# A change to a kernel

A Trainium2 kernel in Tile. Each change is traced through the code before it is run; then its result is given, and at the end why.

## The inputs

From the reference program:

~~~python
D_MODEL = 1024
BATCH = 1
SEQ = 256
DEPTH = 2
DEC_BATCH = 8
DEC_SEQ = 8
PAST_LEN = 2048
PAGE_SIZE = 128
N_META = 16
GLA_HEADS = 4
GLA_DK = D_MODEL // 2 // GLA_HEADS
GLA_DV = D_MODEL // GLA_HEADS
GLA_KEY = GLA_HEADS * GLA_DK
GLA_VAL = GLA_HEADS * GLA_DV
GATE_RANK = 16
GATE_TAU = 16.0
CHUNK = 64
CONV_CH = D_MODEL
CONV_WIDTH = 31
D_FF = 2816
EPS = 1e-6
SPLITS = (GLA_KEY, GLA_KEY, GLA_VAL, GLA_VAL, GATE_RANK, 2 * CONV_CH, D_MODEL, D_MODEL)
D_IN = GLA_KEY * 2 + GLA_VAL * 2 + GATE_RANK + 2 * CONV_CH + 2 * D_MODEL
kernel_name = "gla_conformer_conv_macaron_decode_step"
_first_inputs = setup_inputs
_narrow_inputs = setup_inputs
~~~

The reference program's inputs, by name, type and shape:

~~~text
x_prompt: float32 [1, 256, 1024]
x_sample: float32 [8, 8, 1024]
state_gla: float32 [2, 8, 4, 128, 256]
cache_conv: float32 [2, 8, 30, 1024]
meta_tokens: float32 [16, 1024]
norm_ffn1: float32 [2, 1024]
w_ffn1_gate: float32 [2, 1024, 2816]
w_ffn1_up: float32 [2, 1024, 2816]
w_ffn1_down: float32 [2, 2816, 1024]
norm_mix: float32 [2, 1024]
w_in: float32 [2, 1024, 7184]
w_decay_up: float32 [2, 16, 512]
b_decay: float32 [2, 512]
gla_norm: float32 [2, 1024]
w_dw: float32 [2, 31, 1024]
b_dw: float32 [2, 1024]
conv_norm: float32 [2, 1024]
w_pw: float32 [2, 1024, 1024]
w_out: float32 [2, 1024, 1024]
norm_ffn2: float32 [2, 1024]
w_ffn2_gate: float32 [2, 1024, 2816]
w_ffn2_up: float32 [2, 1024, 2816]
w_ffn2_down: float32 [2, 2816, 1024]
norm_final: float32 [1024]
~~~

## The kernel

This version passes the check below. Parts that the changes do not touch are left out, as marked.

~~~python
from contextlib import ExitStack
import numpy as np
import concourse.bass as bass
import concourse.tile as tile
from concourse import mybir
from concourse._compat import with_exitstack
F32 = mybir.dt.float32
F32R = mybir.dt.float32r
U32 = mybir.dt.uint32
AF = mybir.ActivationFunctionType
ALU = mybir.AluOpType
D = 1024
KB = D // 128
DEPTH = 2
META = 16
SEQ = 256
NS = 8
LS = 8
NSAMP = NS * LS
T = SEQ + NSAMP + META
TY = SEQ + NSAMP
TP = 384
PROMPT = META + SEQ
FF = 2816
FB = FF // 128
HEADS = 4
DK = 128
DV = 256
RANK = 16
TAPS = 31
HIST = TAPS - 1
EPS = 1e-6
TAU = 16.0
UP = HIST + PROMPT
US = HIST + LS
UW = UP + NS * US
CHUNK = 128
HALF = CHUNK // 2
NCH = SEQ // CHUNK
O_Q, O_K, O_V, O_G, O_LR = 0, 512, 1024, 2048, 3072
O_A = O_LR + RANK
O_GA = O_A + D
O_MA = O_GA + D
O_MB = O_MA + D
V_F1, V_MIX, V_GLA, V_CN, V_F2, V_BDW = 0, 16, 32, 48, 64, 80
V_FIN = 96
V_DW = 104
NV = V_DW + DEPTH * KB * TAPS
C_ID = 0
C_SEQ = 128
C_CUM = C_SEQ + NS
TAIL = NSAMP + META
N_CUM = 2 * CHUNK + 2 * TAIL
NC_CONST = C_CUM + N_CUM
V_WIDTH = (352, 344, 344)
V_OFF = (0, 336, 680)
# ... lines 57 to 74 left out
DN_CUT = (0, 6, 11, 17, 22)
def piece_shape(kind, i):
    if kind == "dn":
        return DN_CUT[i % 4 + 1] - DN_CUT[i % 4], 128
    if kind == "v":
        return KB // 4, V_WIDTH[i // 4]
    return KB, 128
class Clocked:
    def __init__(self, eng, add):
        self.eng = eng
        self.add = add
    def __getattr__(self, name):
        fn = getattr(self.eng, name)
        def call(*args, **kw):
            out = kw["out"] if "out" in kw else args[0]
            n = 1
            for x in out.shape[1:]:
                n *= x
            self.add(n * {"reciprocal": 6.25}.get(name, 1.04) + 110.0)
            return fn(*args, **kw)
        return call
@with_exitstack
def trunk_kernel(ctx, tc, wts, x_in, vecs, consts, masks, wdecay, cache, state,
                 y_out, sp_out, ss_out, u_out):
    nc = tc.nc
    PE, ACT, POOL, SP = nc.tensor, nc.scalar, nc.gpsimd, nc.sync
    clock = {"pe": 0.0, "dve": 0.0}
    def dve_time(t):
        clock["dve"] += t
    DVE = Clocked(nc.vector, dve_time)
    def mm(out, a, b, start, stop):
        n = 1
        for x in b.shape[1:]:
            n *= x
        clock["pe"] += (n / 2.4 + 2.5) * (4 if b.dtype == F32 else 1)
        PE.matmul(out, a, b, start=start, stop=stop)
    cst = ctx.enter_context(tc.tile_pool(name="cst", bufs=1))
    wpool = ctx.enter_context(tc.tile_pool(name="wts", bufs=2))
    tmp = ctx.enter_context(tc.tile_pool(name="tmp", bufs=2))
    psum = ctx.enter_context(tc.tile_pool(name="psum", bufs=4, space=bass.MemoryType.PSUM))
    h = cst.tile([128, KB, T], F32, name="h")
    xh = cst.tile([128, KB, TP], F32R, name="xh")
    xl = cst.tile([128, KB, TP], F32R, name="xl")
    u = cst.tile([128, KB, UW], F32, name="u")
    vec = cst.tile([128, NV], F32, name="vec")
    con = cst.tile([128, NC_CONST], F32, name="con")
    msk = cst.tile([128, 3 * 128], U32, name="msk")
    ones_d = cst.tile([128, 128], F32, name="ones_d")
    ones_v = cst.tile([128, 128], F32, name="ones_v")
    eps = cst.tile([128, 1], F32, name="eps")
    one = cst.tile([128, 1], F32, name="one")
    scratch = cst.tile([128, 1], F32, name="scratch")
    probs = [cst.tile([128, 3, 128], F32, name=f"probs{i}") for i in range(2)]
    ident = con[:, C_ID:C_ID + 128]
    seqm = con[:, C_SEQ:C_SEQ + NS]
    def vcol(base, l, b, n=KB):
        return vec[:, base + l * n + b:base + l * n + b + 1]
    def bank(name, tag="mm", bufs=4):
        return psum.tile([128, 512], F32, tag=tag, name=name, bufs=bufs)
    def row(name, bufs=2, dt=F32):
        return tmp.tile([128, T], dt, tag=name, name=name, bufs=bufs)
    def grp(g):
        return slice(g * 128, (g + 1) * 128)
    class Weights:
        RAW = 4
        SPLIT = 5
        LEAD = 3
        def __init__(self):
            self.plan = weight_plan()
            self.raw = {}
            self.hl = {}
            self.loaded = 0
            self.split_to = 0
            self.at = -1
            self.off = [0]
            for kind, _, _, i in self.plan:
                nk, nw = piece_shape(kind, i)
                self.off.append(self.off[-1] + 128 * nk * nw)
        def load(self, upto):
            while self.loaded <= min(upto, len(self.plan) - 1):
                i = self.loaded
                nk, nw = piece_shape(self.plan[i][0], self.plan[i][3])
                t = wpool.tile([128, 1024], F32, tag="raw", name=f"raw{i}", bufs=self.RAW)
                SP.dma_start(t[:, :nk * nw], wts[self.off[i]:self.off[i + 1]].rearrange("(p c) -> p c", p=128))
                self.raw[i] = t
                self.loaded += 1
        def split(self, upto):
            while self.split_to <= min(upto, len(self.plan) - 1):
                i = self.split_to
                kind = self.plan[i][0]
                nk, nw = piece_shape(kind, self.plan[i][3])
                self.load(i)
                raw = self.raw.pop(i)[:, :nk * nw]
                wh = wpool.tile([128, 1024], F32R, tag="wh", name=f"wh{i}", bufs=self.SPLIT)
                wl = wpool.tile([128, 1024], F32R, tag="wl", name=f"wl{i}", bufs=self.SPLIT)
                ACT.copy(wh[:, :nk * nw], raw)
                eng = DVE if kind in ("gu", "dn", "out") else POOL
                eng.tensor_tensor(out=wl[:, :nk * nw], in0=raw, in1=wh[:, :nk * nw].bitcast(F32), op=ALU.subtract)
                self.hl[i] = [t[:, :nk * nw].rearrange("p (k c) -> p k c", k=nk) for t in (wh, wl)]
                self.split_to += 1
        def use(self, kind):
            self.at += 1
            i = self.at
            assert self.plan[i][0] == kind, (self.plan[i], kind)
            self.split(i + self.LEAD)
            self.load(self.split_to + self.RAW - 1)
            return self.hl.pop(i)
    W = Weights()
    tasks = []
    filler = [None]
    def fill():
        if filler[0] is not None and clock["dve"] + 7000.0 < clock["pe"]:
            if next(filler[0], 0) == 0:
                filler[0] = None
    def tick():
        task = tasks.pop(0) if tasks else None
        if task is not None:
            task()
        fill()
    def mm3(out, w, a, k, start, stop, n, wk=None):
        wk = k if wk is None else wk
        wh, wl = w[0][:, wk], w[1][:, wk]
        ah, al = a[0][:, k, 0:n], a[1][:, k, 0:n]
        mm(out[:, 0:n], wh, ah, start, False)
        mm(out[:, 0:n], wh, al, False, False)
        mm(out[:, 0:n], wl, ah, False, stop)
    X = (xh, xl)
    def proj(out, w, a, n=T):
        for k in range(KB):
            mm3(out, w, a, k, k == 0, k == KB - 1, n)
            tick()
    def proj_pair(o0, o1, w0, w1, a, n=T, ready=KB - 1):
        for o, w in ((o0, w0), (o1, w1)):
            for k in range(ready):
                mm3(o, w, a, k, k == 0, False, n)
        for k in range(ready, KB):
            for o, w in ((o0, w0), (o1, w1)):
                mm3(o, w, a, k, False, k == KB - 1, n)
    class Norm:
        def __init__(self):
            self.sum = None
            self.last = None
        def add(self, src, n=T, eng=POOL):
            if self.sum is None:
                self.sum = tmp.tile([128, TP], F32, tag="ssum", name="ssum", bufs=2)
                POOL.memset(self.sum[:, n:TP], 0.0)
                ACT.activation(self.sum[:, 0:n], src, AF.Square)
            else:
                sq = row("sq", bufs=2)
                ACT.activation(sq[:, 0:n], src, AF.Square)
                eng.tensor_tensor(out=self.sum[:, 0:n], in0=self.sum[:, 0:n], in1=sq[:, 0:n], op=ALU.add)
        def rstd(self, ones, n=T):
            return self.inverse(self.mean_sqrt(ones, n), n)
        def add_last(self, src, n=T):
            self.last = row("sq", bufs=2)
            ACT.activation(self.last[:, 0:n], src, AF.Square)
        def mean_sqrt(self, ones, n=T):
            ps = bank("nrm", "aux", 2)
            mm(ps[:, 0:n], ones, self.sum[:, 0:n], True, self.last is None)
            if self.last is not None:
                mm(ps[:, 0:n], ones, self.last[:, 0:n], False, True)
            sd = row("sd", bufs=1)
            ACT.activation(sd[:, 0:n], ps[:, 0:n], AF.Sqrt, bias=eps)
            return sd
        def inverse(self, sd, n=T):
            r = row("rstd", bufs=2)
            DVE.reciprocal(r[:, 0:n], sd[:, 0:n])
            return r
    def emit_x(b, gcol, norm, n=T, add=True):
        src = h[:, b, 0:n]
        ACT.activation(xh[:, b, 0:n], src, AF.Identity, scale=gcol)
        DVE.scalar_tensor_tensor(out=xl[:, b, 0:n], in0=src, scalar=gcol, in1=xh[:, b, 0:n].bitcast(F32),
                                 op0=ALU.mult, op1=ALU.subtract)
        if add:
            norm.add(src, n)
    def ffn(norm, next_block, n=T, ready=KB - 1, aside=None):
        rstd = None
        with tc.tile_pool(name="ffn", bufs=1, reuse_waits="tile") as fp:
            ah = fp.tile([128, FB, T], F32R, name="act_hi")
            al = fp.tile([128, FB, T], F32R, name="act_lo")
# ... lines 255 to 287 left out
    def u_sample(b):
        return u[:, b, UP:UW].rearrange("p (s w) -> p s w", s=NS)
    def mixer(l, norm, next_block):
        last = l == DEPTH - 1
# ... lines 292 to 295 left out
        mp = mx.enter_context(tc.tile_pool(name="mix", bufs=1, reuse_waits="tile"))
        gp = gl.enter_context(tc.tile_pool(name="gla", bufs=1, reuse_waits="tile"))
        kp = kx.enter_context(tc.tile_pool(name="key", bufs=1, reuse_waits="tile"))
        lah = mp.tile([128, 3, 512], F32R, tag="wg", name="lah")
        lal = mp.tile([128, 3, 512], F32R, tag="sb", name="lal")
        qt = gp.tile([128, HEADS, T], F32, name="qt")
        kt = gp.tile([128, HEADS, TP], F32, name="kt")
        kuT = gp.tile([128, 4, HEADS * DK], F32, name="kuT")
        v = gp.tile([128, 3, HEADS * DV], F32, name="v")
        dec = gp.tile([128, HEADS, 2 * NCH + NS], F32, name="dec")
        rT = gp.tile([128, 3], F32, name="rT")
        alr = kp.tile([128, TP], F32R, name="alr")
        wds = kp.tile([128, 512], F32R, name="wds")
        wdec = kp.tile([128, 512], F32, tag="la", name="wdec", bufs=3)
        wdr = kp.tile([128, 512], F32R, tag="la", name="wdr", bufs=3)
        lr = kp.tile([128, 3, RANK], F32, name="lr")
        la = {}
        cum = kp.tile([128, N_CUM], F32R, name="cum")
        lrs = kp.tile([128, 3, 128], F32, name="lrs")
        ku = kp.tile([128, HEADS, TP], F32, name="ku")
# ... lines 316 to 318 left out
        POOL.memset(lrs, 0.0)
        for c in (RANK, 64 + RANK):
            POOL.memset(lrs[:, :, c:c + 1], 1.0)
        ACT.copy(cum, con[:, C_CUM:])
        ACT.copy(wds[0:64], wdec[0:64])
        ACT.copy(wdr[64:128], wdec[64:128])
        POOL.tensor_tensor(out=wds[64:128], in0=wdec[64:128], in1=wdr[64:128].bitcast(F32), op=ALU.subtract)
        POOL.memset(kuT[0:64, 3], 0.0)
        cnorm = Norm()
        ready = [0]
        def conv_gen():
            for b in range(KB):
                while b >= ready[0]:
                    yield 1
                acc = bank("acc", "cv", 1)
                acs = bank("acs", "cs", 1)
                us = u_sample(b)
                accs = acs[:, 0:NSAMP].rearrange("p (s w) -> p s w", s=NS)
                for i in range(TAPS):
                    wcol = vec[:, V_DW + (l * KB + b) * TAPS + i:V_DW + (l * KB + b) * TAPS + i + 1]
                    for o, src in ((acc[:, skip:PROMPT], u[:, b, skip + i:PROMPT + i]), (accs, us[:, :, i:i + LS])):
                        if i == 0:
                            DVE.tensor_scalar(out=o, in0=src, scalar1=wcol, scalar2=vcol(V_BDW, l, b),
                                              op0=ALU.mult, op1=ALU.add)
                        else:
                            DVE.scalar_tensor_tensor(out=o, in0=src, scalar=wcol, in1=o, op0=ALU.mult, op1=ALU.add)
                    if i == TAPS - 1:
                        ACT.copy(u[:, b, 0:SEQ], acc[:, META:PROMPT])
                        ACT.copy(u[:, b, SEQ:TY], acs[:, 0:NSAMP])
                        if not last:
                            ACT.copy(u[:, b, TY:T], acc[:, 0:META])
                        cnorm.add(u[:, b, 0:n], n)
                    yield 1
        conv = conv_gen()
        def decay_lr():
            for c in (0, 64):
                ACT.copy(lrs[:, :, c:c + RANK].bitcast(F32R), lr)
            POOL.tensor_tensor(out=lrs[:, :, 32:32 + RANK], in0=lr, in1=lrs[:, :, 0:RANK], op=ALU.subtract)
        def decay_alr():
            pt = bank("plr", "aux", 2)
            for g in range(3):
                PE.transpose(pt[:, grp(g)], lrs[:, g], ident)
                clock["pe"] += 108.0
            ACT.copy(alr, pt[:, :TP])
        pz = {}
        def decay_z(g):
            pz[g] = bank("pz", *(("aux", 2) if g < 2 else ("mm", 4)))
            mm(pz[g], alr[:, grp(g)], wds, True, True)
            la[g] = kp.tile([128, 512], F32, tag="la", name="la", bufs=3)
            ACT.activation(la[g], pz[g], AF.Abs)
        def decay_exp():
            for g in range(3):
                ACT.activation(la[g], la[g], AF.Exp, scale=-1.0)
        def decay_ln():
            for g in range(3):
                ACT.activation(la[g], la[g], AF.Ln, bias=one)
        def decay_min(g):
            DVE.scalar_tensor_tensor(out=la[g], in0=pz[g], scalar=0.0, in1=la[g], op0=ALU.min, op1=ALU.subtract)
        def decay_split(g):
            ACT.copy(lah[:, g], la[g])
            POOL.tensor_tensor(out=lal[:, g], in0=la[g], in1=lah[:, g].bitcast(F32), op=ALU.subtract)
        def cumulate(out, hd, g):
            hs = slice(hd * DK, (hd + 1) * DK)
            m = cum[:, 0:2 * CHUNK] if g < NCH else cum[:, 2 * CHUNK:N_CUM]
            mm(out, lah[:, g, hs], m, True, False)
            mm(out, lal[:, g, hs], m, False, True)
        def decay_prompt(hd):
            pb = bank("pb", "aux", 2)
            for g in range(NCH):
                cumulate(pb[:, 2 * g * CHUNK:2 * (g + 1) * CHUNK], hd, g)
            v4 = pb.rearrange("p (g x c) -> p g x c", g=NCH, x=2)
            for dst, x, sign in ((qt, 0, 1.0), (kt, 0, -1.0), (ku, 1, 1.0)):
                ACT.activation(dst[:, hd, 0:SEQ].rearrange("p (g c) -> p g c", g=NCH), v4[:, :, x], AF.Exp,
                               scale=sign / TAU)
            ACT.activation(dec[:, hd, 0:2 * NCH], pb[:, CHUNK - 1::CHUNK], AF.Exp, scale=1.0 / TAU)
        def decay_tail(h0):
            pb = bank("pbt", "aux", 2)
            for e in range(2):
                cumulate(pb[:, 2 * e * TAIL:2 * (e + 1) * TAIL], h0 + e, NCH)
            v4 = pb[:, 0:4 * TAIL].rearrange("p (h x c) -> p h x c", h=2, x=2)
            hh = slice(h0, h0 + 2)
            for dst, x, sign in ((qt, 0, 1.0), (kt, 0, -1.0), (ku, 1, 1.0)):
                ACT.activation(dst[:, hh, SEQ:T], v4[:, :, x], AF.Exp, scale=sign / TAU)
            ACT.activation(dec[:, hh, 2 * NCH:], v4[:, :, 0, LS - 1:NSAMP:LS], AF.Exp, scale=1.0 / TAU)
        def decay_end():
            POOL.memset(ku[:, :, CHUNK - 1:SEQ:CHUNK], 1.0)
        def v_proj(i):
            nw = V_WIDTH[i]
            pv = [bank("pv") for _ in range(3)]
            for c in range(4):
                wh, wl = W.use("v")
                for g in range(3):
                    for k in range(2):
                        kk = 2 * c + k
                        mm(pv[g][:, :nw], xh[:, kk, grp(g)], wh[:, k], kk == 0, False)
                        mm(pv[g][:, :nw], xl[:, kk, grp(g)], wh[:, k], False, False)
                        mm(pv[g][:, :nw], xh[:, kk, grp(g)], wl[:, k], False, kk == KB - 1)
                        tick()
            nv = nw - (RANK if i == 0 else 0)
            if i == 0:
                for g in range(3):
                    ACT.activation(lr[:, g], pv[g][:, nv:nw], AF.Identity, scale=rT[:, g:g + 1])
            for g in range(3):
                ACT.activation(v[:, g, V_OFF[i]:V_OFF[i] + nv], pv[g][:, :nv], AF.Identity, scale=rT[:, g:g + 1])
        shared = {}
        def glu_block(j):
            pa, pg = bank("pa"), bank("pga")
            w0 = W.use("glu")
            if j == 0:
                w1 = W.use("glu")
                proj_pair(pg, pa, w0, w1, X)
                shared["rstd"] = norm.rstd(ones_d)
                pt = bank("rT", "aux", 2)
                for g in range(3):
                    mm(pt[:, g:g + 1], norm.sum[:, grp(g)], ones_d[:, 0:1], True, True)
                sT = tmp.tile([128, 3], F32, tag="sT", name="sT", bufs=1)
                ACT.activation(sT, pt[:, 0:3], AF.Sqrt, bias=eps)
                DVE.reciprocal(rT, sT)
            else:
                proj(pg, w0, X)
            DVE.tensor_tensor(out=pg[:, :T], in0=pg[:, :T], in1=shared["rstd"], op=ALU.mult)
            s = row("gate", bufs=2)
            ACT.activation(s, pg[:, :T], AF.Sigmoid)
            if j:
                w1 = W.use("glu")
                proj(pa, w1, X)
            DVE.tensor_tensor(out=pa[:, :T], in0=pa[:, :T], in1=shared["rstd"], op=ALU.mult)
            DVE.tensor_tensor(out=u[:, j, HIST:HIST + META], in0=pa[:, TY:T], in1=s[:, TY:T], op=ALU.mult)
            DVE.tensor_tensor(out=u[:, j, HIST + META:UP], in0=pa[:, :SEQ], in1=s[:, :SEQ], op=ALU.mult)
            DVE.tensor_tensor(
                out=u_sample(j)[:, :, HIST:US],
                in0=pa[:, SEQ:TY].rearrange("p (s w) -> p s w", s=NS),
                in1=s[:, SEQ:TY].rearrange("p (s w) -> p s w", s=NS), op=ALU.mult)
            SP.dma_start(u_out[l, j], u[:, j])
            ready[0] = j + 1
            if j == 0:
                filler[0] = conv
        for j in range(3):
            glu_block(j)
        rstd = shared["rstd"]
        v_proj(0)
        at = {0: decay_lr, 6: decay_alr, 14: decay_exp, 18: decay_ln, 70: decay_end}
        for g in range(3):
            at.update({10 + g: lambda g=g: decay_z(g), 24 + g: lambda g=g: decay_min(g),
                       32 + 2 * g: lambda g=g: decay_split(g)})
        for hd in range(HEADS):
            at[48 + 3 * hd] = lambda hd=hd: decay_prompt(hd)
        at.update({60: lambda: decay_tail(0), 64: lambda: decay_tail(2)})
        tasks.extend([at.get(k) for k in range(71)])
        v_proj(1)
        v_proj(2)
        for j in range(3, KB):
            glu_block(j)
        assert not tasks
        for hd in range(HEADS):
            pq = bank("pq")
            proj(pq, W.use("in"), X, n)
            DVE.scalar_tensor_tensor(out=pq[:, 0:n], in0=pq[:, 0:n], scalar=DK ** -0.5, in1=rstd[:, 0:n],
                                     op0=ALU.mult, op1=ALU.mult)
            DVE.tensor_tensor(out=qt[:, hd, 0:n], in0=pq[:, 0:n], in1=qt[:, hd, 0:n], op=ALU.mult)
        def transposes(hd):
            pt = bank("ptr", "aux", 2)
            for g in range(3):
                PE.transpose(pt[:, grp(g)], ku[:, hd, grp(g)], ident)
                clock["pe"] += 108.0
            hs = slice(hd * DK, (hd + 1) * DK)
            ACT.copy(kuT[:, 0:3, hs], pt[:, :384].rearrange("p (g d) -> p g d", g=3))
            ACT.copy(kuT[64:128, 3, hs], pt[64:128, grp(2)])
        for hd in range(HEADS):
            pk = bank("pk")
            proj(pk, W.use("in"), X)
            DVE.tensor_tensor(out=pk[:, :T], in0=pk[:, :T], in1=rstd, op=ALU.mult)
            DVE.tensor_tensor(out=kt[:, hd, :T], in0=pk[:, :T], in1=kt[:, hd, :T], op=ALU.mult)
            DVE.tensor_tensor(out=ku[:, hd, :T], in0=pk[:, :T], in1=ku[:, hd, :T], op=ALU.mult)
            tasks.extend([None] * (7 if hd else 17) + [lambda hd=hd: transposes(hd)])
        def gate_block(b, fn, dst):
            pg = bank("pgate")
            proj(pg, W.use("in"), X, n)
            DVE.tensor_tensor(out=pg[:, 0:n], in0=pg[:, 0:n], in1=rstd[:, 0:n], op=ALU.mult)
            if dst is not None:
                ACT.activation(dst[:, b, 0:n], pg[:, 0:n], fn)
            else:
                s = row("gate", bufs=2)
                ACT.activation(s[:, 0:n], pg[:, 0:n], fn)
                POOL.tensor_tensor(out=wg[:, b, 0:n], in0=wg[:, b, 0:n], in1=s[:, 0:n], op=ALU.mult)
        wg = mp.tile([128, KB, T], F32, tag="wg", name="wg")
        sb = mp.tile([128, KB, T], F32, tag="sb", name="sb")
        gate_block(0, AF.Silu, wg)
        gate_block(1, AF.Silu, wg)
        gate_block(2, AF.Silu, wg)
        while tasks:
            tick()
        kx.close()
        hp = gl.enter_context(tc.tile_pool(name="heads", bufs=1, reuse_waits="tile"))
        s0 = {}
        def load_s0(i):
            if i < 2 * HEADS:
                t = hp.tile([128, NS // 2, DV], F32, tag="s0", name="s0", bufs=3)
                SP.dma_start(t, state[l, i // 2, i % 2])
                s0[i] = t
        for i in range(3):
            load_s0(i)
        def scores(hd, st):
            ps = bank("sc")
            for g in range(3):
                e = min((g + 1) * 128, n)
                mm(ps[:, g * 128:e], kt[:, hd, grp(g)], qt[:, hd, g * 128:e], True, True)
            DVE.copy_predicated(probs[hd % 2].rearrange("p g c -> p (g c)")[:, :n], msk[:, :n], ps[:, :n])
        def prompt_state(hd, st, part):
# ... lines 528 to 530 left out
            if part == 0:
                sp = st["sp"] = hp.tile([128, 2 * NCH, DV], F32, tag="sp", name="sp", bufs=1)
                mm(pu[:, 0:DV], kuT[:, 3, ks], v[:, 2, vs], True, True)
                ACT.activation(sp[:, 0], pu[:, 0:DV], AF.Identity, scale=dec[:, hd, 1:2])
                return
            sp = st["sp"]
            for g in range(NCH):
                mm(pu[:, g * DV:(g + 1) * DV], kuT[:, g, ks], v[:, g, vs], True, True)
            for g in range(NCH):
                if g:
                    ACT.activation(sp[:, 2 * g], sp[:, 2 * g - 1], AF.Identity, scale=dec[:, hd, 2 * g + 1:2 * g + 2])
                DVE.scalar_tensor_tensor(out=sp[:, 2 * g + 1], in0=sp[:, 2 * g], scalar=dec[:, hd, 2 * g:2 * g + 1],
                                         in1=pu[:, g * DV:(g + 1) * DV], op0=ALU.mult, op1=ALU.add)
            SP.dma_start(sp_out[l, hd], sp[:, 2 * NCH - 1])
        def prompt_out(hd, st, vb):
            sp = st["sp"]
            pr = probs[hd % 2]
            o = st["o", vb] = bank("o")
            vs = slice(hd * DV + vb * 128, hd * DV + (vb + 1) * 128)
            ss = slice(vb * 128, (vb + 1) * 128)
            for g in range(NCH):
                mm(o[:, grp(g)], v[:, g, vs], pr[:, g], True, False)
                mm(o[:, grp(g)], sp[:, 2 * g, ss], qt[:, hd, grp(g)], False, True)
            mm(o[:, SEQ:n], v[:, 2, vs], pr[:, 2, 0:n - SEQ], True, False)
        def mask_ku(hd, st):
            km = st["km"] = hp.tile([64, NS, DK], F32, tag="km", name="km", bufs=1)
            src = kuT[0:64, 2, hd * DK:(hd + 1) * DK]
            POOL.tensor_tensor(out=km, in0=src.unsqueeze(1).to_broadcast([64, NS, DK]),
                               in1=seqm[0:64].unsqueeze(2).to_broadcast([64, NS, DK]), op=ALU.mult)
        def sample_out(hd, st, half, vb):
            t = s0[2 * hd + half]
            for i in range(NS // 2):
                s = half * (NS // 2) + i
                cs = slice(SEQ + s * LS, SEQ + (s + 1) * LS)
                mm(st["o", vb][:, cs], t[:, i, vb * 128:(vb + 1) * 128], qt[:, hd, cs], False, s == NS - 1)
        def sample_state(hd, st, p):
            km = st["km"]
            pus = [bank("upds", "aux", 2) for _ in range(2)]
            for e in range(2):
                for half in range(2):
                    s = half * (NS // 2) + 2 * p + e
                    r = slice(32 * half, 32 * half + 32)
                    mm(pus[half][:, e * DV:(e + 1) * DV], km[r, s], v[r, 2, hd * DV:(hd + 1) * DV], True, True)
            for half in range(2):
                t = s0[2 * hd + half]
                for e in range(2):
                    i = 2 * p + e
                    s = half * (NS // 2) + i
                    DVE.scalar_tensor_tensor(out=t[:, i], in0=t[:, i], scalar=dec[:, hd, 2 * NCH + s:2 * NCH + s + 1],
                                             in1=pus[half][:, e * DV:(e + 1) * DV], op0=ALU.mult, op1=ALU.add)
            if p == 1:
                for half in range(2):
                    SP.dma_start(ss_out[l, hd, half], s0.pop(2 * hd + half))
                    load_s0(2 * hd + half + 3)
        def head_evict(hd, st):
            ot = st["ot"] = hp.tile([128, 2, T], F32, tag="ot", name="ot", bufs=1)
            st["n"] = Norm()
            for vb in range(2):
                ACT.copy(ot[:, vb, 0:n], st["o", vb][:, 0:n])
                st["n"].add(ot[:, vb, 0:n], n)
        def head_norm_a(hd, st):
            st["sd"] = st["n"].mean_sqrt(ones_v, n)
        def head_norm_b(hd, st):
            r = st["n"].inverse(st["sd"], n)
            ot = st["ot"]
            for vb in range(2):
                b = 2 * hd + vb
                DVE.scalar_tensor_tensor(out=ot[:, vb, 0:n], in0=ot[:, vb, 0:n], scalar=vcol(V_GLA, l, b),
                                         in1=r[:, 0:n], op0=ALU.mult, op1=ALU.mult)
                POOL.tensor_tensor(out=wg[:, b, 0:n], in0=wg[:, b, 0:n], in1=ot[:, vb, 0:n], op=ALU.mult)
        hs = [{} for _ in range(HEADS)]
        def head_start(hd):
            st = hs[hd]
            return {0: lambda: (scores(hd, st), mask_ku(hd, st)), 1: lambda: prompt_state(hd, st, 0),
                    2: lambda: prompt_state(hd, st, 1)}
        def head_tasks(hd):
            st = hs[hd]
            at = {
                0: lambda: prompt_out(hd, st, 0),
                3: lambda: prompt_out(hd, st, 1),
                7: lambda: sample_out(hd, st, 0, 0),
                9: lambda: sample_out(hd, st, 0, 1),
                11: lambda: sample_out(hd, st, 1, 0),
                13: lambda: (sample_out(hd, st, 1, 1), head_evict(hd, st)),
                15: lambda: sample_state(hd, st, 0),
                18: lambda: sample_state(hd, st, 1),
            }
            if hd:
                at[5] = lambda: head_norm_a(hd - 1, hs[hd - 1])
                at[10] = lambda: head_norm_b(hd - 1, hs[hd - 1])
            if hd + 1 < HEADS:
                at.update({21 + k: f for k, f in head_start(hd + 1).items()})
            else:
                at[23] = lambda: head_norm_a(hd, st)
                at[28] = lambda: head_norm_b(hd, st)
            return [at.get(k) for k in range(29)]
        at = head_start(0)
        tasks.extend([at.get(k) for k in range(9)])
        for hd in range(HEADS):
            tasks.extend(head_tasks(hd))
        for b in range(3, KB):
            gate_block(b, AF.Silu, wg)
        for b in range(KB):
            gate_block(b, AF.Sigmoid, None)
        cn = {}
        def conv_norm_a():
            cn["sd"] = cnorm.mean_sqrt(ones_d, n)
        def conv_norm_b():
            cn["r"] = cnorm.inverse(cn["sd"], n)
        def conv_scale(b):
            cb = u[:, b, 0:n]
            DVE.scalar_tensor_tensor(out=cb, in0=cb, scalar=vcol(V_CN, l, b), in1=cn["r"][:, 0:n],
                                     op0=ALU.mult, op1=ALU.mult)
        def conv_act():
            for b in range(KB):
                ACT.activation(u[:, b, 0:n], u[:, b, 0:n], AF.Silu)
        def conv_split(b):
            cb = u[:, b, 0:n]
            ACT.copy(cn["ch"][:, b, 0:n], cb)
            DVE.tensor_tensor(out=cn["cl"][:, b, 0:n], in0=cb, in1=cn["ch"][:, b, 0:n].bitcast(F32), op=ALU.subtract)
        for b in range(KB):
            if b == 2:
                while next(conv, 0):
                    pass
                filler[0] = None
                while tasks:
                    tick()
                gl.close()
                lp = mx.enter_context(tc.tile_pool(name="late", bufs=1, reuse_waits="tile"))
                cn["ch"] = lp.tile([128, KB, T], F32R, name="ch")
                cn["cl"] = lp.tile([128, KB, T], F32R, name="cl")
                mh = lp.tile([128, KB, T], F32R, name="mh")
                ml = lp.tile([128, KB, T], F32R, name="ml")
                tasks.extend([None] * 7 + [conv_norm_a, None, None, None, conv_norm_b, None, None])
                for c in range(KB):
                    tasks.extend([lambda c=c: conv_scale(c), None])
                tasks.append(conv_act)
                for c in range(KB):
                    tasks.append(lambda c=c: conv_split(c))
            gate_block(b, AF.Sigmoid, sb)
        while tasks:
            tick()
        C = (cn["ch"], cn["cl"])
        def merge(b, pp):
            DVE.tensor_tensor(out=pp[:, 0:n], in0=pp[:, 0:n], in1=sb[:, b, 0:n], op=ALU.mult)
            DVE.tensor_tensor(out=pp[:, 0:n], in0=pp[:, 0:n], in1=wg[:, b, 0:n], op=ALU.add)
            ACT.copy(mh[:, b, 0:n], pp[:, 0:n])
            DVE.tensor_tensor(out=ml[:, b, 0:n], in0=pp[:, 0:n], in1=mh[:, b, 0:n].bitcast(F32),
                              op=ALU.subtract)
        p0, p1 = bank("pw"), bank("pw")
        w0, w1 = W.use("pw"), W.use("pw")
# ... lines 682 to 688 left out
        def residual(b, po):
            DVE.tensor_tensor(out=h[:, b, 0:n], in0=po[:, 0:n], in1=h[:, b, 0:n], op=ALU.add)
            next_block(b)
        M = (mh, ml)
# ... lines 693 to 702 left out
    with tc.manual_schedule():
        SP.dma_start(vec[:, :V_DW], vecs[:, :V_DW])
        SP.dma_start(h[:, 0:2], x_in[:, 0:2])
        W.load(1)
        SP.dma_start(h[:, 2:5], x_in[:, 2:5])
        SP.dma_start(h[:, 5:KB], x_in[:, 5:KB])
        W.load(W.RAW - 1)
        DVE.memset(eps, EPS)
        DVE.memset(ones_d, 1.0 / D)
        DVE.memset(ones_v, 1.0 / DV)
        ACT.activation(scratch, eps, AF.Square)
# ... lines 714 to 716 left out
        def block_to(base, l, n=T):
            nm = Norm()
            return nm, (lambda b: emit_x(b, vcol(base, l, b), nm, n))
        def side_loads(l):
            ACT.dma_start(u, cache[l])
            if l == 0:
                SP.dma_start(con, consts)
                SP.dma_start(msk, masks)
                SP.dma_start(vec[:, V_DW:], vecs[:, V_DW:])
                zero = tmp.tile([128, KB], F32, tag="zero", name="zero", bufs=1)
                DVE.memset(zero, 0.0)
                for t in (xh, xl):
                    ACT.copy(t[:, :, T:TP], zero.unsqueeze(2).to_broadcast([128, KB, TP - T]))
# ... lines 730 to 757 left out
def kernel(**inputs):
# ... lines 759 to 762 left out
    def blocks(w):
        k, n = w.shape
        return w.reshape(k // 128, 128, n).transpose(1, 0, 2)
# ... lines 766 to 772 left out
        nk, nw = piece_shape(kind, i)
# ... lines 774 to 793 left out
    wts = np.concatenate(flat)
    tok = np.concatenate([a["x_prompt"][0], a["x_sample"].reshape(NSAMP, D), a["meta_tokens"]], axis=0)
    x_in = np.ascontiguousarray(tok.T.reshape(KB, 128, T).transpose(1, 0, 2))
    def cols(v):
        return v.reshape(-1, 128).T
# ... lines 799 to 849 left out
    args = [nc.dram_tensor(f"in_{k}", v.shape, mybir.dt.from_np(v.dtype), kind="ExternalInput").ap()
            for k, v in feeds.items()]
    args += [nc.dram_tensor(f"out_{k}", s, F32, kind="ExternalOutput").ap() for k, s in outs.items()]
# ... lines 853 to 858 left out
    us = ub[:, :, :, UP:].reshape(DEPTH, KB, 128, NS, US)[..., US - HIST:]
    us = us.transpose(0, 3, 4, 1, 2).reshape(DEPTH, NS, HIST, D)
    sp = np.asarray(res["out_sp"]).reshape(DEPTH, 1, HEADS, DK, DV)
# ... lines 862 to 865 left out
~~~

## The check

Each version is built for the chip and then run in the instruction-level simulator with its race detector on. The run must end, and the outputs must be finite and agree with the reference within bounds. A version can fail by a data race, a semaphore race, a deadlock, NaN or inf, wrong values, a read of memory that it has not written, or a refusal by the build. The simulator fills memory that was never written with NaN and refuses most reads of bytes that still belong to an earlier tile. Tile gives a tile its slot at its first write; tiles of one tag take their slots in the order in which the code first writes them, while other ready work may be reordered; a deadlock over slots is found when the kernel is built. The race detector takes semaphore waits and drains, with what follows from them, as order. Queue order serves between TensorE's matmuls and transposes, except in the row-tile case below; on another engine it does not order a compute instruction's write after an earlier compute instruction's read, whatever the distance. It also counts as data races, when nothing orders them, two engines on one PSUM bank and 32-partition quadrant, reads included; two matmuls from different row tiles of one tiling mode into one bank and quadrant; and two Pool instructions in which different Q7 cores both read or both write the same 16 partitions, the cores being counted from each operand's start partition. A wait on an engine's compute instruction covers its earlier compute instructions. Most reads of SBUF or PSUM bytes last written under another tensor's name are refused, padding included.

## Change 1, to the kernel above

~~~diff
--- before.py
+++ after.py
@@ -182,6 +182,15 @@
     W = Weights()
     tasks = []
     filler = [None]
+    due = []
+    now = [0]
+    def later(ticks, fn):
+        due.append((now[0] + ticks, fn))
+    def settle(all_of_it=False):
+        for item in sorted(due, key=lambda x: x[0]):
+            if all_of_it or item[0] <= now[0]:
+                due.remove(item)
+                item[1]()
     def fill():
         if filler[0] is not None and clock["dve"] + 7000.0 < clock["pe"]:
             if next(filler[0], 0) == 0:
@@ -190,6 +199,8 @@
         task = tasks.pop(0) if tasks else None
         if task is not None:
             task()
+        now[0] += 1
+        settle()
         fill()
     def mm3(out, w, a, k, start, stop, n, wk=None):
         wk = k if wk is None else wk
@@ -334,7 +345,7 @@
                 acs = bank("acs", "cs", 1)
                 us = u_sample(b)
                 accs = acs[:, 0:NSAMP].rearrange("p (s w) -> p s w", s=NS)
-                for i in range(TAPS):
+                for i in range(HIST):
                     wcol = vec[:, V_DW + (l * KB + b) * TAPS + i:V_DW + (l * KB + b) * TAPS + i + 1]
                     for o, src in ((acc[:, skip:PROMPT], u[:, b, skip + i:PROMPT + i]), (accs, us[:, :, i:i + LS])):
                         if i == 0:
@@ -342,13 +353,19 @@
                                               op0=ALU.mult, op1=ALU.add)
                         else:
                             DVE.scalar_tensor_tensor(out=o, in0=src, scalar=wcol, in1=o, op0=ALU.mult, op1=ALU.add)
-                    if i == TAPS - 1:
-                        ACT.copy(u[:, b, 0:SEQ], acc[:, META:PROMPT])
-                        ACT.copy(u[:, b, SEQ:TY], acs[:, 0:NSAMP])
-                        if not last:
-                            ACT.copy(u[:, b, TY:T], acc[:, 0:META])
-                        cnorm.add(u[:, b, 0:n], n)
+                    if b and i == TAPS // 2:
+                        cnorm.add(u[:, b - 1, 0:n], n)
                     yield 1
+                wcol = vec[:, V_DW + (l * KB + b) * TAPS + HIST:V_DW + (l * KB + b) * TAPS + HIST + 1]
+                ends = [(u[:, b, 0:SEQ], u[:, b, UP - SEQ:UP], acc[:, META:PROMPT]),
+                        (u[:, b, SEQ:TY].rearrange("p (s w) -> p s w", s=NS), us[:, :, HIST:US], accs)]
+                if not last:
+                    ends.insert(0, (acc[:, 0:META], u[:, b, HIST:HIST + META], acc[:, 0:META]))
+                for o, src, old in ends:
+                    DVE.scalar_tensor_tensor(out=o, in0=src, scalar=wcol, in1=old, op0=ALU.mult, op1=ALU.add)
+                if not last:
+                    DVE.tensor_copy(out=u[:, b, TY:T], in_=acc[:, 0:META])
+                yield 1
         conv = conv_gen()
         def decay_lr():
             for c in (0, 64):
@@ -404,7 +421,12 @@
             POOL.memset(ku[:, :, CHUNK - 1:SEQ:CHUNK], 1.0)
         def v_proj(i):
             nw = V_WIDTH[i]
+            nv = nw - (RANK if i == 0 else 0)
             pv = [bank("pv") for _ in range(3)]
+            def evict(g):
+                if i == 0:
+                    ACT.activation(lr[:, g], pv[g][:, nv:nw], AF.Identity, scale=rT[:, g:g + 1])
+                ACT.activation(v[:, g, V_OFF[i]:V_OFF[i] + nv], pv[g][:, :nv], AF.Identity, scale=rT[:, g:g + 1])
             for c in range(4):
                 wh, wl = W.use("v")
                 for g in range(3):
@@ -414,12 +436,8 @@
                         mm(pv[g][:, :nw], xl[:, kk, grp(g)], wh[:, k], False, False)
                         mm(pv[g][:, :nw], xh[:, kk, grp(g)], wl[:, k], False, kk == KB - 1)
                         tick()
-            nv = nw - (RANK if i == 0 else 0)
-            if i == 0:
-                for g in range(3):
-                    ACT.activation(lr[:, g], pv[g][:, nv:nw], AF.Identity, scale=rT[:, g:g + 1])
-            for g in range(3):
-                ACT.activation(v[:, g, V_OFF[i]:V_OFF[i] + nv], pv[g][:, :nv], AF.Identity, scale=rT[:, g:g + 1])
+                    if c == 3:
+                        evict(g)
         shared = {}
         def glu_block(j):
             pa, pg = bank("pa"), bank("pga")
@@ -449,7 +467,7 @@
                 out=u_sample(j)[:, :, HIST:US],
                 in0=pa[:, SEQ:TY].rearrange("p (s w) -> p s w", s=NS),
                 in1=s[:, SEQ:TY].rearrange("p (s w) -> p s w", s=NS), op=ALU.mult)
-            SP.dma_start(u_out[l, j], u[:, j])
+            later(8, lambda: SP.dma_start(u_out[l, j], u[:, j]))
             ready[0] = j + 1
             if j == 0:
                 filler[0] = conv
@@ -457,14 +475,14 @@
             glu_block(j)
         rstd = shared["rstd"]
         v_proj(0)
-        at = {0: decay_lr, 6: decay_alr, 14: decay_exp, 18: decay_ln, 70: decay_end}
+        at = {0: decay_lr, 12: decay_alr, 29: decay_exp, 30: decay_ln, 102: decay_end}
         for g in range(3):
-            at.update({10 + g: lambda g=g: decay_z(g), 24 + g: lambda g=g: decay_min(g),
-                       32 + 2 * g: lambda g=g: decay_split(g)})
+            at.update({26 + g: lambda g=g: decay_z(g), 40 + g: lambda g=g: decay_min(g),
+                       50 + 3 * g: lambda g=g: decay_split(g)})
         for hd in range(HEADS):
-            at[48 + 3 * hd] = lambda hd=hd: decay_prompt(hd)
-        at.update({60: lambda: decay_tail(0), 64: lambda: decay_tail(2)})
-        tasks.extend([at.get(k) for k in range(71)])
+            at[64 + 5 * hd] = lambda hd=hd: decay_prompt(hd)
+        at.update({86: lambda: decay_tail(0), 94: lambda: decay_tail(2)})
+        tasks.extend([at.get(k) for k in range(103)])
         v_proj(1)
         v_proj(2)
         for j in range(3, KB):
@@ -541,7 +559,7 @@
                     ACT.activation(sp[:, 2 * g], sp[:, 2 * g - 1], AF.Identity, scale=dec[:, hd, 2 * g + 1:2 * g + 2])
                 DVE.scalar_tensor_tensor(out=sp[:, 2 * g + 1], in0=sp[:, 2 * g], scalar=dec[:, hd, 2 * g:2 * g + 1],
                                          in1=pu[:, g * DV:(g + 1) * DV], op0=ALU.mult, op1=ALU.add)
-            SP.dma_start(sp_out[l, hd], sp[:, 2 * NCH - 1])
+            later(8, lambda: SP.dma_start(sp_out[l, hd], sp[:, 2 * NCH - 1]))
         def prompt_out(hd, st, vb):
             sp = st["sp"]
             pr = probs[hd % 2]
@@ -580,8 +598,9 @@
                                              in1=pus[half][:, e * DV:(e + 1) * DV], op0=ALU.mult, op1=ALU.add)
             if p == 1:
                 for half in range(2):
-                    SP.dma_start(ss_out[l, hd, half], s0.pop(2 * hd + half))
-                    load_s0(2 * hd + half + 3)
+                    t = s0.pop(2 * hd + half)
+                    later(6, lambda half=half, t=t: SP.dma_start(ss_out[l, hd, half], t))
+                    later(18 + half, lambda half=half: load_s0(2 * hd + half + 3))
         def head_evict(hd, st):
             ot = st["ot"] = hp.tile([128, 2, T], F32, tag="ot", name="ot", bufs=1)
             st["n"] = Norm()
@@ -598,6 +617,25 @@
                 DVE.scalar_tensor_tensor(out=ot[:, vb, 0:n], in0=ot[:, vb, 0:n], scalar=vcol(V_GLA, l, b),
                                          in1=r[:, 0:n], op0=ALU.mult, op1=ALU.mult)
                 POOL.tensor_tensor(out=wg[:, b, 0:n], in0=wg[:, b, 0:n], in1=ot[:, vb, 0:n], op=ALU.mult)
+        cn = {}
+        def conv_norm_a():
+            cn["sd"] = cnorm.mean_sqrt(ones_d, n)
+        def conv_norm_b():
+            cn["r"] = cnorm.inverse(cn["sd"], n)
+        def conv_scale(b):
+            cb = u[:, b, 0:n]
+            DVE.scalar_tensor_tensor(out=cb, in0=cb, scalar=vcol(V_CN, l, b), in1=cn["r"][:, 0:n],
+                                     op0=ALU.mult, op1=ALU.mult)
+        def conv_act(b):
+            ACT.activation(u[:, b:b + KB // 2, 0:n], u[:, b:b + KB // 2, 0:n], AF.Silu)
+        def conv_flush():
+            while next(conv, 0):
+                pass
+            filler[0] = None
+        def conv_split(b):
+            cb = u[:, b, 0:n]
+            ACT.copy(cn["ch"][:, b, 0:n], cb)
+            DVE.tensor_tensor(out=cn["cl"][:, b, 0:n], in0=cb, in1=cn["ch"][:, b, 0:n].bitcast(F32), op=ALU.subtract)
         hs = [{} for _ in range(HEADS)]
         def head_start(hd):
             st = hs[hd]
@@ -621,8 +659,10 @@
             if hd + 1 < HEADS:
                 at.update({21 + k: f for k, f in head_start(hd + 1).items()})
             else:
-                at[23] = lambda: head_norm_a(hd, st)
-                at[28] = lambda: head_norm_b(hd, st)
+                at.update({2: conv_flush, 10: lambda: cnorm.add(u[:, KB - 1, 0:n], n), 14: conv_norm_a,
+                           17: conv_norm_b, 23: lambda: head_norm_a(hd, st), 25: lambda: head_norm_b(hd, st)})
+                for b, k in enumerate((19, 20, 21, 22, 24, 26, 27, 28)):
+                    at[k] = lambda b=b: conv_scale(b)
             return [at.get(k) for k in range(29)]
         at = head_start(0)
         tasks.extend([at.get(k) for k in range(9)])
@@ -632,41 +672,21 @@
             gate_block(b, AF.Silu, wg)
         for b in range(KB):
             gate_block(b, AF.Sigmoid, None)
-        cn = {}
-        def conv_norm_a():
-            cn["sd"] = cnorm.mean_sqrt(ones_d, n)
-        def conv_norm_b():
-            cn["r"] = cnorm.inverse(cn["sd"], n)
-        def conv_scale(b):
-            cb = u[:, b, 0:n]
-            DVE.scalar_tensor_tensor(out=cb, in0=cb, scalar=vcol(V_CN, l, b), in1=cn["r"][:, 0:n],
-                                     op0=ALU.mult, op1=ALU.mult)
-        def conv_act():
-            for b in range(KB):
-                ACT.activation(u[:, b, 0:n], u[:, b, 0:n], AF.Silu)
-        def conv_split(b):
-            cb = u[:, b, 0:n]
-            ACT.copy(cn["ch"][:, b, 0:n], cb)
-            DVE.tensor_tensor(out=cn["cl"][:, b, 0:n], in0=cb, in1=cn["ch"][:, b, 0:n].bitcast(F32), op=ALU.subtract)
         for b in range(KB):
             if b == 2:
-                while next(conv, 0):
-                    pass
-                filler[0] = None
                 while tasks:
                     tick()
+                settle(True)
                 gl.close()
                 lp = mx.enter_context(tc.tile_pool(name="late", bufs=1, reuse_waits="tile"))
                 cn["ch"] = lp.tile([128, KB, T], F32R, name="ch")
                 cn["cl"] = lp.tile([128, KB, T], F32R, name="cl")
                 mh = lp.tile([128, KB, T], F32R, name="mh")
                 ml = lp.tile([128, KB, T], F32R, name="ml")
-                tasks.extend([None] * 7 + [conv_norm_a, None, None, None, conv_norm_b, None, None])
-                for c in range(KB):
-                    tasks.extend([lambda c=c: conv_scale(c), None])
-                tasks.append(conv_act)
-                for c in range(KB):
-                    tasks.append(lambda c=c: conv_split(c))
+                tasks.extend([lambda: conv_act(0), None, lambda: conv_split(0), None, None])
+                tasks.append(lambda: conv_act(KB // 2))
+                for c in range(1, KB):
+                    tasks.extend([None] * 4 + [lambda c=c: conv_split(c)])
             gate_block(b, AF.Sigmoid, sb)
         while tasks:
             tick()
~~~

### Trace

**Step 1. The hunks.**
- `due`, `now`, `later`, `settle`: a tick-counted queue. `tick` advances `now`, settles, then fills.
- `conv_gen`: 30 taps in the loop. The last tap goes straight into `u` on DVE (PSUM `acc`, `acs`, tags `cv`, `cs`), and `cnorm.add` runs one block late.
- `v_proj`: the eviction happens per group, touching `lr`, `v` and three `mm` banks.
- `glu_block`: the `u_out` DMA is delayed 8 ticks.
- Decay table: spread over 103 ticks, touching `aux`, one `mm` bank, `la`, `lah`, `lal`.
- `sp_out` is delayed 8, `ss_out` 6, `load_s0` 18 and 19 (tags `sp`, `s0`).
- Conv normalisation moves into head 3's tasks (tags `ssum`, `sd`, `rstd`, `aux`).
- Late part: `settle(True)`, two `conv_act` halves, splits five ticks apart.

**Step 2. `settle` and the closures.** It iterates over a sorted copy, and `due.remove(item)` matches a tuple by the identity of its function. The lambdas capture `j`, `hd`, `sp` as locals of one call, and `t`, `half` are bound as defaults. No late binding is left.

**Step 3. Last tap, overlapping operands.** UP = 30 + 272 = 302. For the prompt, `out` is u[0:256] and `src` is u[46:302], while tap 30 for outputs 16..271 reads u[46:302], which agrees. The meta part, inserted first, reads u[30:46] before that range is overwritten. The sample part writes u[256:320] and reads from 302+30 = 332 upward, so its sources survive. Only then does `DVE.tensor_copy(out=u[:, b, TY:T]...)` write u[320:336], whose bytes 332..335 were read just before.

Can the overlap corrupt? The output is 46 elements below its source, so an ascending stream is right. The danger the Trainium skill describes under VectorE's 2x_2P mode needs a single source with both sides in SBUF; here a second tensor, `acc`, comes from PSUM, so that mode is excluded. One PSUM input per instruction is legal too.

**Step 4. `u_out` against the in-place write.** The DMA is created at most 8 ticks after block j. The conv generator advances one yield per tick and needs 30 loop yields before the last tap of j. `conv_flush` comes far later; after block 7 there are already 32 ticks of `pq` projections. The DMA therefore precedes the overwrite in the code, and Tile supplies the write-after-read wait.

**Step 5. cnorm.** Block b adds b-1 at i == 15, so blocks 0..6 are covered; block 7 is added at head 3's index 10, after `conv_flush` at 2. `conv_norm_a` at 14 then sees all eight. `conv_scale` starts at 19, after the squares.

**Step 6. v_proj and banks.** `evict(g)` follows the closing matmul of group g and reads a bank that the next group does not write. `lr` is complete before `decay_lr`, since the tasks are added after `v_proj(0)`.

Ticks: `v_proj(1)` 0..23, `v_proj(2)` 24..47. `decay_z(2)` at 28 takes the fourth `mm` bank after `pv[2]` was first written in that tick; `decay_min(2)` at 42 frees it before `glu_block(3)` at 48. `pz[0]`, `pz[1]` hold both `aux` banks from 26 to 41, and no other `aux` user falls between; `decay_prompt` begins at 64. Blocks 3..7 give 80 more ticks, up to 127, so 103 tasks empty before `assert not tasks`.

**Step 7. s0 and sp.** `sample_state(hd, 1)` runs at index 18. `ss_out` is created at the end of index 23, and the loads at the next head's indices 6 and 7. For head 0 this loads tiles 3 and 4; head 1 reads tile 2 at 7 and tile 3 at 11. For head 1, tiles 5 and 6; head 2 reads 4 at 7 and 5 at 11. Head 2 loads 7, read by head 3 at 11. Each load follows the store of the tile whose slot it takes. The `sp` store comes at its own head's index 1 (index 0 for head 0), before the new `sp` write at index 22. All deferred accesses are emitted by `settle(True)` before `gl.close()`.

**Step 8. `ssum`, `sd`, `aux` under the moved normalisation.** `ssum` has two slots: cnorm's until 14, and one head's at a time (head 2's ends at 5, head 3's begins at 13). `sd` has one slot: conv's is written at 14 and last read at 17, head 3's is written at 23. `nrm` at 14 is read by its Sqrt before `sample_state` at 15 and 18 needs the slot. These close.

**Step 9. The `rstd` tag.** `inverse` uses `row("rstd", bufs=2)`. How many are live together?
- `shared["rstd"]`, written in `glu_block(0)`, is read by every `gate_block`, including `gate_block(b, AF.Sigmoid, sb)` for b = 2..7 after all head tasks. One slot is taken throughout.
- Heads 0..2 use the other in turn; head 2's is done at head 3's index 10.
- `conv_norm_b` at 17 writes `cn["r"]`, taking the second slot.
- `conv_scale(b)` reads it at 19, 20, 21, 22, 24, 26, 27, 28 for b = 0..7.
- `head_norm_b(3)` at 25 calls `inverse`, whose `DVE.reciprocal` first-writes a third `rstd` tile.

At index 25 `cn["r"]` still has readers at 26, 27 and 28, namely `conv_scale(5)`, `(6)` and `(7)`. The third tile must wait for one of two tiles to end. `shared["rstd"]` ends after the later gate blocks. `cn["r"]` ends after three DVE instructions that stand behind the waiting reciprocal on the same engine. In code order that is a cycle. The earlier code had no such overlap: conv's inverse came after all head tasks had drained.

**Step 10. Can reordering break the cycle?** The three `conv_scale` instructions do not depend on the reciprocal, so a scheduler free to lift ready work could run them first. The body is under `with tc.manual_schedule():`, whose name points to the written order being kept; VectorE's queue is strict FIFO, so at run time nothing passes a blocked instruction. This is the one uncertainty.

**Step 11. Late part.** `conv_act(0)` precedes `conv_split(0)`, and `conv_act(4)` at 5 precedes split 1 at 10. The 41 tasks fit in 48 ticks. Omitted lines of `ffn` and `prompt_state` do not bear on `rstd` lifetimes here.

**Step 12. Weighing.** Values, bounds and PSUM use close. The `rstd` tag needs three live tiles with two slots, with the releasing reads behind the waiting write on DVE. The forecast is a slot deadlock found at build, unless the scheduler lifts the last `conv_scale` instructions.

Verdict before the run: it deadlocks (chance of passing: 22 in 100).

### Result

The version deadlocked.

~~~text
DeadlockException: Deadlock detected!
Tile rstd_5306 (needed by I-5307, InstReciprocal from kernel.py::94) is waiting for a slot of tag 'rstd' (without tag= or offset=, a tile's tag is its name) of pool 'tmp' (bufs=2); all of that tag's slots are held by rstd_2577, rstd_5263.
Tile raw137_5329 (needed by I-5330, InstDMACopy from kernel.py::158) is waiting for a slot of tag 'raw' of pool 'wts' (bufs=4); all of that tag's slots are held by raw133_5035, raw134_5104, raw135_5184, raw136_5255.
If the tiles on a line above must be live at the same time, raise bufs= for their tag or give some of them another tag.
  line 873, in kernel: with tile.TileContext(nc) as tc:
~~~

## Trying a fix

Step 9 found it. The message's `rstd_5306`, wanted by reciprocal I-5307, is the tile of `head_norm_b` at 25; holders `rstd_2577` and `rstd_5263` fit `shared["rstd"]` and `cn["r"]`. The repair must put every `conv_scale` before that `inverse`; reordering needs no extra slot. The `raw137_5329` line lies behind it.

~~~diff
--- before.py
+++ after.py
@@ -661,6 +661,6 @@
             else:
                 at.update({2: conv_flush, 10: lambda: cnorm.add(u[:, KB - 1, 0:n], n), 14: conv_norm_a,
-                           17: conv_norm_b, 23: lambda: head_norm_a(hd, st), 25: lambda: head_norm_b(hd, st)})
-                for b, k in enumerate((19, 20, 21, 22, 24, 26, 27, 28)):
+                           17: conv_norm_b, 23: lambda: head_norm_a(hd, st), 28: lambda: head_norm_b(hd, st)})
+                for b, k in enumerate((19, 20, 21, 22, 24, 25, 26, 27)):
                     at[k] = lambda b=b: conv_scale(b)
             return [at.get(k) for k in range(29)]
~~~

The eighth `conv_scale` now stands at 27 and `head_norm_b` at 28, so `cn["r"]` has no reader behind the waiting reciprocal and two slots serve. `sd` stays held from 23 to 28 with no other writer between. The list keeps 29 entries, all drained before `gl.close()`. No memory is added. The risk left is a second fault hidden by the build failure, such as another slot or a race in the moved last tap; the recount of banks, `s0` and `sp` found none. Chance of passing: 86 in 100.

The patched version gave wrong values.

~~~text
output 0 (1, 256, 1024): relative error 4.781e-01 (under 2e-2 is asked for); farthest at (0, 88, 712): -22.44329261779785 for -7.8760833740234375
output 1 (8, 8, 1024): relative error 4.753e-01 (under 2e-2 is asked for); farthest at (7, 3, 801): -0.3602515459060669 for -15.836343765258789
output 2 (2, 1, 4, 128, 256): relative error 3.095e-01 (under 2e-2 is asked for); farthest at (1, 0, 0, 103, 47): 25.98698616027832 for -56.97229766845703
output 3 (2, 1, 30, 1024): relative error 2.968e-01 (under 2e-2 is asked for); farthest at (1, 0, 21, 523): -6.537399768829346 for -0.7229120135307312
output 4 (2, 8, 4, 128, 256): relative error 3.592e-01 (under 2e-2 is asked for); farthest at (1, 0, 3, 91, 148): 121.84619903564453 for 26.972755432128906
output 5 (2, 8, 30, 1024): relative error 2.900e-01 (under 2e-2 is asked for); farthest at (1, 0, 29, 145): 2.852675676345825 for 12.573342323303223
~~~

### A second try, on top of the first

The first fault is gone: the build no longer stops on `rstd`, and a fault it hid shows. The message gives relative errors of 0.29 to 0.478 in all six outputs, the printed extremes of 2 to 5 lying in layer 1. In `head_tasks(3)`, `if hd:` sets `at[10]` to `head_norm_b(2)`; the change's `at.update` then gives key 10 to the block 7 `cnorm.add`. The dict keeps one value, so head 2's `inverse`, its scaling of `ot` and its multiply into `wg` blocks 4 and 5 never run. Wrong blocks reach `merge`, and layer 1 inherits them. Step 9 counted that lost task as present. Both need an index. Key 8 is free, after `conv_flush` at 2 and before `conv_norm_a` at 14. The other printed tables share no key.

~~~diff
--- before.py
+++ after.py
@@ -660,5 +660,5 @@
                 at.update({21 + k: f for k, f in head_start(hd + 1).items()})
             else:
-                at.update({2: conv_flush, 10: lambda: cnorm.add(u[:, KB - 1, 0:n], n), 14: conv_norm_a,
+                at.update({2: conv_flush, 8: lambda: cnorm.add(u[:, KB - 1, 0:n], n), 14: conv_norm_a,
                            17: conv_norm_b, 23: lambda: head_norm_a(hd, st), 28: lambda: head_norm_b(hd, st)})
                 for b, k in enumerate((19, 20, 21, 22, 24, 25, 26, 27)):
~~~

Index 10 runs `head_norm_b(2)` again, so `wg` blocks 4 and 5 get their factor, and the block 7 squares still enter the sum before 14. The restored `inverse` takes an `rstd` slot at 10 and ends there, before `cn["r"]` at 17; `sd` runs 5 to 10, then 14 to 17, then 23 to 28. The `ot` tile is read at 10 and replaced at 13. What remains is a second error behind the same wrong values, as in the overlapping last tap, which recounts correctly. Chance of passing: 90 in 100.

The patched version passed the check.

The run confirms the two-slot order on `rstd`, the lost key and all outputs in bounds; no run was made on a chip. Only the first try's edit was run alone. "The repair must put every `conv_scale` before that `inverse`" is too strong: the message offers a larger `bufs=` or another tag. The patch cures both faults without undoing a hunk, giving up only the earlier place of head 3's `head_norm_b`.

## Why change 1 failed

The slot rule decides the first fault: under `manual_schedule`, a new first write of a tag whose slots are all held must come after the last read of a tile that it can replace, where that read is on the same engine. The check states that a tag's tiles are first written in code order. Before the change, conv's inverse ran only after all head tasks had drained, so two slots served.

A dict rule decides the second: `at.update` replaces the value of a key that is already set, without an error, so two tasks on one index leave one. Earlier, head 3's added entries were 23 and 28, which `if hd:` does not set. The build failure hid this fault, because wrong values show only in a version that runs.

On a chip. The build stops while the instructions are being ordered, so no program exists and nothing reaches a chip.

The trace in hindsight. The forecast of a slot deadlock was right, and step 9 decided it. Two steps hold a false statement that bears on the faults. Step 9 says that head 2's tile is done at head 3's index 10, but that call never runs, since the block 7 `cnorm.add` replaces it under key 10. Step 12 says that the values close; the first try's run gave wrong values in all six outputs, and the patched version, which moves that add to 8, passed. Recounted, the 24 ticks of each `v_proj`, the 80 ticks of blocks 3 to 7, the store at index 23, the loads at the next head's 6 and 7, and the 41 late tasks all hold.

Step 1 is also inexact, without effect on the forecast: outside the last layer the meta part's last tap goes into `acc` and is then copied into `u`, as step 3 has it, and splits 0 and 1 stand eight ticks apart, not five.

Step 10 read the order from the name `manual_schedule`, a guess. The result settles that doubt: the later scales were not lifted past the reciprocal. Step 11's remark that omitted lines do not bear on `rstd` rests on unseen text, though the message names only two holders. The trace named no second fault; comparing the keys of `at` in `head_tasks` before counting lifetimes would have shown it.

To carry over. When work that writes or reads a rotating tag is moved among other users of that tag, list every live tile with its last read in written order. Under `manual_schedule`, a new first write with all slots held must come after the last read of a tile it can replace, where that read is on the same engine. When tasks are added to a table by index, check that no index is already taken.
